# A change to a kernel

A Trainium2 kernel in Tile. Each change is traced through the code before it is run; then its result is given, and at the end why.

## The inputs

From the reference program:

~~~python
D_MODEL = 1024
BATCH = 1
SEQ = 512
DEPTH = 1
GRID_W = 64
CTX_LEN = 256
D_MIX = D_MODEL
GLA_WIDTH = D_MIX // 2
POOL_WIDTH = D_MIX - GLA_WIDTH
GLA_HEADS = 4
GLA_DV = GLA_WIDTH // GLA_HEADS
GLA_DK = GLA_DV // 2
GLA_QK = GLA_HEADS * GLA_DK
GATE_RANK = 16
GATE_NORMALIZER = 16.0
GLA_CHUNK = 64
POOL_GROUPS = 4
POOL_GC = POOL_WIDTH // POOL_GROUPS
POOL_WINDOWS = (2, 4, 8, 16)
N_EXPERTS = 32
TOP_K = 4
D_FF = D_MODEL
SWIGLU_LIMIT = 7.0
SWIGLU_ALPHA = 1.702
EXPERT_BLOCK = 128
N_MOD = 6
EPS = 1e-6
D_IN = 2 * GLA_QK + 2 * GLA_WIDTH + 2 * GATE_RANK + POOL_WIDTH
SPLIT_POINTS = (GLA_QK, 2 * GLA_QK, 2 * GLA_QK + GLA_WIDTH, 2 * GLA_QK + 2 * GLA_WIDTH,
                2 * GLA_QK + 2 * GLA_WIDTH + GATE_RANK, 2 * GLA_QK + 2 * GLA_WIDTH + 2 * GATE_RANK)
CHUNK = 64
D_MIX_2 = D_MODEL
N_GROUPS = 4
GW = D_MIX_2 // N_GROUPS
HEAD_DIM = 64
N_HEADS_GROUP = GW // HEAD_DIM
ATTN_LEFT_CHUNKS = 8
N_BAND = ATTN_LEFT_CHUNKS + 1
REL_CLIP = 256
NEG_INF = -1e30
def setup_inputs(seed=0):
    out = dict(first_inputs(seed))
    for name, value in second_inputs(seed + 1).items():
        if name != "x":
            out[name + "_2"] = value
    return out
def setup_inputs(seed=0):
    import zlib
    import numpy as np
    out = dict(_drawn_inputs(seed))
    spreads = {}
    factors = {'norm_mix_w': 3.553,
     'gla_norm_w': 6.421,
     'b_router': 20.713,
     'b_gu': 33.716,
     'b_down': 39.03,
     'attn_rel_bias_2': 2.909,
     'rwkv_w2_2': 4.448,
     'rwkv_a0_2': 2.799,
     'rwkv_ln_b_2': 5.35,
     'lru_ba_2': 64.0,
     'lru_bx_2': 41.637,
     'norm_mlp_w': 8.0}
    for name, (base, spread) in spreads.items():
        noise = np.random.default_rng([zlib.crc32(name.encode()), seed]).standard_normal(out[name].shape)
        drawn = base * np.exp(spread * noise) if base else spread * noise
        out[name] = __import__('jax').numpy.asarray(drawn.astype(out[name].dtype))
    for name, factor in factors.items():
        out[name] = (out[name] * factor).astype(out[name].dtype)
    return out
~~~

## The kernel

This version passes the check below. Parts that the changes do not touch are left out, as marked.

~~~python
from collections import deque
from contextlib import ExitStack
import numpy as np
import concourse.bass as bass
import concourse.tile as tile
from concourse import mybir
from concourse._compat import with_exitstack
F32 = mybir.dt.float32
F32R = mybir.dt.float32r
F16 = mybir.dt.float16
BF16 = mybir.dt.bfloat16
I32 = mybir.dt.int32
# ... lines 13 to 16 left out
PSUM = bass.MemoryType.PSUM
DRAM = bass.MemoryType.DRAM
P = 128
T = 512
D = 1024
KD = D // P
NT = T // P
TC = 256
NTC = TC // P
TA = T + TC
NE = 32
FF = 1024
# ... lines 29 to 34 stand in the diff
WIN2_ORDER = (2560, 2048, 1792, 2304, 768, 1536, 1024, 1280, 0, 256, 512, 2688, 2944)
SMALLS = [
    ("cvec", 16), ("b_ada", 48), ("norm_mix_w", 8), ("b_gk", 4), ("gla_norm_w", 1), ("pool_scale", 4),
    ("lb_logits", 2), ("hgrn_norm", 2), ("mu", 7), ("w0", 2), ("a0", 2),
    ("k_k", 2), ("k_a", 2), ("r_k", 2), ("ln_w", 2), ("ln_b", 2), ("conv_w", 8), ("conv_b", 2), ("ba", 2),
# ... lines 40 to 56 left out
CONSTS2 = [(f"lv{l}", 64) for l in LEVELS] + [("m_lt", 64), ("m_le", 64), ("blk", 128)]
# ... lines 58 to 63 left out
def shape_consts2():
# ... lines 65 to 71 left out
    c["blk"] = np.arange(128)[:, None] // 64 == np.arange(128)[None, :] // 64
    return np.ascontiguousarray(np.concatenate([np.asarray(c[n], np.float32) for n, _ in CONSTS2], axis=1))
# ... lines 74 to 81 left out
    same = (s // 64) == (t // 64)
# ... lines 83 to 94 left out
def pool_consts():
    rows, cols = T // 64, 64
    out = np.zeros((4, T, T), np.float32)
    def one(n, w):
        pos = np.arange(n)
        lo = w // 2
# ... lines 101 to 107 left out
        mc, cc = one(cols, w)
# ... lines 109 to 111 left out
def smalls_layout(i):
    def cm(v):
# ... lines 114 to 138 left out
class Ring:
    def __init__(self, nc):
        self.nc = nc
        self.free, self.live, self.limit = deque(), deque(), {}
        self.plan, self.tiles, self.issued = [], {}, 0
    def extend(self, pool, n, prefix=None):
        self.limit[id(pool)] = prefix
        for _ in range(n):
# ... lines 147 to 149 left out
    def fill(self):
        while self.issued < len(self.plan) and self.free:
            pool = self.free.popleft()
            key, shape, src = self.plan[self.issued]
# ... lines 154 to 156 left out
            t = pool.tile(shape, F32, tag="ring", name=f"w_{self.issued}")
# ... lines 158 to 161 left out
    def get(self, key):
        self.fill()
        return self.tiles[key]
    def done(self, n=1):
        for _ in range(n):
# ... lines 167 to 170 left out
def tile_blocks(ctx, tc, A, out, taps=None, stop=None):
    nc = tc.nc
    V, S, G, PE = nc.vector, nc.scalar, nc.gpsimd, nc.tensor
    uid = [0]
    def tl(pool, shape, dt=F32, tag=None, bufs=None):
        uid[0] += 1
        kw = {}
        if bufs is not None:
            kw["bufs"] = bufs
        return pool.tile(shape, dt, tag=tag, name=f"{tag}_{uid[0]}", **kw)
# ... lines 181 to 183 left out
    def mm(o, l, r, start, stop):
        PE.matmul(o, l, r, start=start, stop=stop, skip_group_check=True)
    def rsqrt(pool, y, x, scale, eps, n):
        m = tl(pool, [P, n], F32, "rsq_m", 2)
        V.tensor_scalar(m, x, scale, eps, op0=ALU.mult, op1=ALU.add)
        h = tl(pool, [P, n], I32, "rsq_h", 2)
        V.tensor_scalar(h, m.bitcast(I32), 1, None, op0=ALU.arith_shift_right)
# ... lines 191 to 199 left out
    ringp = ctx.enter_context(tc.tile_pool(name="ringp", bufs=NRING, side="right"))
# ... lines 201 to 212 left out
    def SM(n, j=None):
        a, b = SOFF[n]
        return sm[:, a:b] if j is None else sm[:, a + j:a + j + 1]
    ring = Ring(nc)
    ring.extend(ringp, NRING)
    crp = ctx.enter_context(ExitStack())
    prp = crp.enter_context(tc.tile_pool(name="prp", bufs=NFIRST, side="right", reuse_waits="tile"))
# ... lines 220 to 267 left out
    def split(pool, src, tag, bufs, shape=None):
        shape = list(shape or src.shape)
        hi = tl(pool, shape, F32R, tag + "h", bufs)
        lo = tl(pool, shape, F32R, tag + "l", bufs)
        S.copy(hi, src)
        V.tensor_tensor(lo, src, hi.bitcast(F32), op=ALU.subtract)
        return hi, lo
# ... lines 275 to 277 left out
    with ExitStack() as c1:
        ps = c1.enter_context(tc.tile_pool(name="ps1", bufs=8, space=PSUM))
        def bank(shape=None, bufs=None):
            return tl(ps, shape or [P, 512], F32, "bank")
        def ada_rest(pool, rows, half):
# ... lines 283 to 296 left out
            for q in range(4):
                pq = bank()
                mm(pq, ones, acc[:, q * 512:(q + 1) * 512], True, True)
                hs = slice((q % 2) * 512, (q % 2) * 512 + 512)
# ... lines 301 to 306 left out
        with ExitStack() as c2:
            with ExitStack() as c3:
                px = c3.enter_context(tc.tile_pool(name="px", bufs=1, side="right", reuse_waits="tile"))
# ... lines 310 to 320 left out
                for i in range(6):
                    junk = tl(pn, [P, D], BF16, "junk", 2)
                    src = xt[:, i, :] if i < NT else ct[:, i - NT, :]
# ... lines 324 to 341 left out
                for i in range(6):
                    src = xt[:, i, :] if i < NT else ct[:, i - NT, :]
# ... lines 344 to 358 left out
                pg = c2.enter_context(tc.tile_pool(name="pg", bufs=1, reuse_waits="tile"))
# ... lines 360 to 370 left out
                def wblk(a, w):
                    hi = tl(px, [P, KD, 256], F32R, "wbh", 2)
                    lo = tl(px, [P, KD, 256], F32R, "wbl", 2)
                    src = ring.get(("win", a))
# ... lines 375 to 399 left out
                hi, lo = wblk(256, 256)
                for b in range(2):
                    cm_gemm(hi, lo, b * P, XC, lambda acc, t0, n, b=b: S.copy(qk[f"k{b}"][:, t0:t0 + n], acc[:, :n]))
                for half in range(2):
                    hi, lo = wblk(512 + 256 * half, 256)
                    tm_gemm(hi, lo, [4, 5, 0, 1, 2, 3],
                            lambda acc, i, half=half: S.copy(vt[:, i, half * 256:half * 256 + 256], acc[:, :256]))
                hi, lo = wblk(0, 256)
# ... lines 408 to 410 left out
                hi, lo = wblk(1536, 128)
                cm_gemm(hi, lo, 0, XC, lambda acc, t0, n: S.copy(r_sb[:, t0:t0 + n], acc[0:32, :n]))
                for half in range(2):
                    hi, lo = wblk(1568 + 256 * half, 256)
                    tm_gemm(hi, lo, range(NT),
                            lambda acc, i, half=half: S.copy(plt[:, i, half * 256:half * 256 + 256], acc[:, :256]))
                for half in range(2):
                    hi, lo = wblk(1024 + 256 * half, 256)
# ... lines 419 to 429 left out
            pmix = c1.enter_context(tc.tile_pool(name="pmix", bufs=1, side="right", reuse_waits="tile"))
            mix = tl(pmix, [P, KD, T], F32, "mix")
            with tc.tile_pool(name="ppool", bufs=1, reuse_waits="tile") as pq_:
# ... lines 433 to 445 left out
            pl = c2.enter_context(tc.tile_pool(name="pl", bufs=1, reuse_waits="tile"))
# ... lines 447 to 451 left out
            for j in range(4):
                e = tl(pl, [P, TA], F32, f"cum{j}", 1)
                m = tl(pl, [P, TA], F32, "gm", 4)
                for (t0, n) in ((0, T), (T, TC)):
                    pz = bank()
# ... lines 457 to 472 left out
            at = [tl(pl, [P, NT, P], F32, f"at{dr}", 1) for dr in range(2)]
# ... lines 474 to 476 left out
            for pr in range(2):
                for j in (pr, 2 + pr):
# ... lines 479 to 487 left out
                    qi = tl(pl, [P, T], F32, "qi", 3)
                    dm = tl(pl, [P, T], F32, "gt2", 2)
                    kl = tl(pl, [P, TA], F32, "gm", 4)
# ... lines 491 to 502 left out
                    klt = tl(pl, [P, 6, P], F32, "klt", 2)
# ... lines 504 to 536 left out
                for hh in range(2):
                    h = 2 * pr + hh
                    rw = slice(hh * 64, hh * 64 + 64)
# ... lines 540 to 547 left out
                    po = bank()
                    first = True
                    for i in range(NT):
# ... lines 551 to 553 left out
                        first = False
# ... lines 555 to 560 left out
                    sq = tl(pl, [P, T], F32, "gt2", 2)
# ... lines 562 to 569 left out
        prow = c1.enter_context(tc.tile_pool(name="prow", bufs=1, side="right", reuse_waits="tile"))
# ... lines 571 to 574 left out
        with tc.tile_pool(name="pada", bufs=1, reuse_waits="tile") as pada:
# ... lines 576 to 580 left out
        prt = cr.enter_context(tc.tile_pool(name="prt", bufs=1, reuse_waits="tile"))
# ... lines 582 to 596 left out
        with tc.tile_pool(name="pwo", bufs=1, reuse_waits="tile") as pw:
# ... lines 598 to 629 left out
            for i in range(NT):
# ... lines 631 to 659 left out
                nm = tl(pw, [P, 1], F32, "nm", 2)
# ... lines 661 to 694 left out
            cmx = tl(pw, [P, 4], F32, "cmx")
# ... lines 696 to 703 left out
    with ExitStack() as c1:
        prg = c1.enter_context(tc.tile_pool(name="prg", bufs=NMOE, side="right", reuse_waits="tile"))
        ring.extend(prg, NMOE, ("gu", "dn"))
        pe = c1.enter_context(tc.tile_pool(name="pe", bufs=1, reuse_waits="tile"))
        ps = c1.enter_context(tc.tile_pool(name="ps2", bufs=1, space=PSUM, reuse_waits="tile"))
# ... lines 709 to 712 left out
        for n in range(3):
            braw = tl(pe, [P, FF], F32, "yout", 2)[0:NE]
            src = A["b_gu"][:, n * FF:(n + 1) * FF] if n < 2 else A["b_down"]
# ... lines 716 to 724 left out
        def tr_bank(shape=None):
# ... lines 726 to 817 left out
    with tc.If(nr > 0):
        with tc.tile_pool(name="pov", bufs=1) as pv, tc.tile_pool(name="psv", bufs=1, space=PSUM) as pz:
            pmc = tl(pv, [P, NE, NT], F16, "pmc")
            V.tensor_copy(pmc, pm16)
            with tc.For_i(0, nr, 1):
                V.tensor_scalar(pmc, pmc, -float(P), None, op0=ALU.add)
                with tc.For_i(0, NE, 1) as ev:
# ... lines 825 to 850 left out
                    def turned(src, tag):
                        t = tl(pv, [P, KD, P], F32, tag)
                        for hf in range(2):
# ... lines 854 to 857 left out
                            S.copy(t[:, hf * 4:hf * 4 + 4, :], p4.rearrange("p (k c) -> p k c", c=P))
                        return t
                    xT = turned(xg, "xT")
                    pgu = tl(pz, [P, 2 * FF], F32, "pgu")
# ... lines 862 to 878 left out
                    pdn = tl(pz, [P, D], F32, "pdn")
# ... lines 880 to 891 left out
    if True:
        if stop == "moe":
            for nm, t_ in (("y", y_dram),):
                if taps and nm in taps:
                    nc.sync.dma_start(taps[nm], t_)
            return
    x2_dram = tl(dram, [T, D], F32, "x2_dram")
    cgo = ctx.enter_context(ExitStack())
# ... lines 900 to 905 stand in the diff
    hl_ = tl(phT, [P, KD, T], F32R, "h2l")
    def transposed(pool, bank, src, dst_h, dst_l, i):
        ts = slice(i * P, (i + 1) * P)
        for hf in range(2):
            pt = bank()
            for k in range(4):
                PE.transpose(pt[:, k * P:(k + 1) * P], src[:, (hf * 4 + k) * P:(hf * 4 + k + 1) * P], ident)
            p3 = pt.rearrange("p (k c) -> p k c", c=P)
            ks = slice(hf * 4, hf * 4 + 4)
            S.copy(dst_h[:, ks, ts], p3)
            V.tensor_tensor(dst_l[:, ks, ts], p3, dst_h[:, ks, ts].bitcast(F32), op=ALU.subtract)
    with tc.tile_pool(name="pf", bufs=1, reuse_waits="tile") as pf, \
            tc.tile_pool(name="psf", bufs=1, space=PSUM, reuse_waits="tile") as psf:
# ... lines 919 to 922 left out
        for i in range(NT):
# ... lines 924 to 946 left out
            transposed(pf, lambda: tl(psf, [P, 512], F32, "tr", 4), t, hh_, hl_, i)
    tap("h2h", hh_.bitcast(F32))
    tap("h2l", hl_.bitcast(F32))
# ... lines 950 to 952 left out
    ck = ctx.enter_context(ExitStack())
    pk = ck.enter_context(tc.tile_pool(name="pk", bufs=1, reuse_waits="tile"))
# ... lines 955 to 959 left out
    def C2(n):
        return cs2[:, COFF2[n][0]:COFF2[n][1]]
# ... lines 962 to 964 left out
        return ap.rearrange("p (n c) -> p n c", c=P)
    def hs(hh):
        return slice(hh * 64, hh * 64 + 64)
# ... lines 968 to 980 stand in the diff
    pwb = cwb.enter_context(tc.tile_pool(name="pwb", bufs=1, side="right", reuse_waits="tile"))
    prx = ctx.enter_context(ExitStack())
    pr = prx.enter_context(tc.tile_pool(name="prw", bufs=1, reuse_waits="tile"))
    def gemms():
        blocks = []
        for a in WIN2_ORDER:
            w = 128 if a == 2560 else 256
            for b in range(w // P):
# ... lines 989 to 1008 stand in the diff
            yield
    def received(cb, acc):
        if 14 <= cb < 21:
            j = cb - 14
# ... lines 1013 to 1019 stand in the diff
            gin[cb] = x
        elif cb in (21, 22):
            x = tl(pgo, [P, T + 3], F32, f"in{cb}")
            G.memset(x[:, 0:3], 0.0)
            S.copy(x[:, 3:T + 3], acc)
            gin[cb] = x
        else:
# ... lines 1027 to 1029 left out
            else:
                S.copy(t, acc)
            gin[cb] = t
    KAPPA = float(np.exp(-0.5))
# ... lines 1034 to 1042 stand in the diff
        bs = slice(b * P, (b + 1) * P)
        if b == 0:
            lora = tl(pw, [P, 256], F32, "lora")
            nc.scalar.dma_start(lora, A["lora"])
            gin["lora"] = lora
            S.activation(lo[0:32], lo[0:32], AF.Tanh)
            S.activation(lo[64:128], lo[64:128], AF.Sigmoid)
        lora = gin["lora"]
        sg, av = wide("sg"), wide("av")
        pz = bk()
        mm(pz, lora[0:32, bs], lo[0:32, :], True, True)
        S.activation(sg, pz, AF.Sigmoid, bias=SM("w0", b))
# ... lines 1055 to 1064 stand in the diff
        cs3 = c64(cs)
        V.tensor_tensor(phi[:, 0:7], cs3[:, 0:7, 63], cs3[:, 0:7, 31], op=ALU.subtract)
        V.tensor_tensor(phi[:, 0:7], phi[:, 0:7], cs3[:, 1:8, 31], op=ALU.add)
        S.activation(phi[:, 0:7], phi[:, 0:7], AF.Exp, scale=-KAPPA)
        ep = wide("ep")
        V.tensor_tensor(c64(ep), cs3, cs3[:, :, 31:32].broadcast_to([P, 8, 64]), op=ALU.subtract)
        V.tensor_tensor(sg, ep, sg, op=ALU.subtract)
        S.activation(sg, sg, AF.Exp, scale=-KAPPA)
        S.activation(cs, ep, AF.Exp, scale=KAPPA)
        S.activation(ep, ep, AF.Exp, scale=-KAPPA)
        while 16 + b not in gin:
            yield
        k_ = gin[16 + b]
        kk, sq = wide("kk"), wide("sq")
        S.mul(kk, k_, SM("k_k", b))
        S.activation(sq, kk, AF.Square)
        pz = bk([P, NT, 2])
        for i in range(NT):
            mm(pz[:, i], sq[:, i * P:(i + 1) * P], C2("blk")[:, 0:P:64], True, True)
        n8, r8 = tl(pw, [P, 8], F32, "n8", 2), tl(pw, [P, 8], F32, "r8", 2)
        V.tensor_scalar(n8, pz.rearrange("p n h -> p (n h)"), 1e-24, None, op0=ALU.max)
        rsqrt(pw, r8, n8, 1.0, 0.0, 8)
        yield
        V.tensor_scalar(sq, av, -1.0, SM("k_a", b), op0=ALU.add, op1=ALU.mult)
        k2 = k_
        V.scalar_tensor_tensor(k2, sq, 1.0, k_, op0=ALU.add, op1=ALU.mult)
        kt = wide("kt")
        V.tensor_tensor(kt, k2, cs, op=ALU.mult)
# ... lines 1093 to 1100 stand in the diff
                mm(pz[hs(hh), i * P:(i + 1) * P], r8[:, 2 * i + hh:2 * i + hh + 1].broadcast_to([P, 64]), ident, True, True)
        V.tensor_tensor(kk, kk, pz, op=ALU.mult)
        ar = tl(pw, [P, NT, 2, P], F32, "ar", 1)
        V.scalar_tensor_tensor(ar[:, :, 0, :], t128(kk), -1.0, t128(sg), op0=ALU.mult, op1=ALU.mult)
        V.tensor_tensor(ar[:, :, 1, :], t128(r_), t128(ep), op=ALU.mult)
        V.tensor_tensor(kk, kk, av, op=ALU.mult)
        bt = wide("bt")
        V.tensor_tensor(bt, kk, cs, op=ALU.mult)
        yield
        lb = tl(pw, [P, 2, NT, 3, 64], F32, "lb", 1)
        lk = tl(pw, [P, 2, NT, 2, 64], F32, "lk", 1)
        m2 = cs2[:, COFF2["m_lt"][0]:COFF2["m_le"][1]].rearrange("p (z c) -> p z c", z=2)
        for src, dst in ((bt, lb), (kt, lk)):
            pl4 = [bk([P, NT, 2, 64]) for _ in range(2)]
            for i in range(NT):
                for cc in range(2):
                    for hh in range(2):
                        mm(pl4[hh][hs(cc), i], src[hs(hh), i * P + cc * 64:i * P + cc * 64 + 64],
                           ar[hs(hh), i, :, hs(cc)], True, True)
# ... lines 1120 to 1123 left out
        ktm, vtm = (tl(pw, [P, NT, P], F32, n, 1) for n in ("ktm", "vtm"))
        while 18 + b not in gin:
            yield
        v_ = gin[18 + b]
        for n, src in enumerate((None, bt, kt, v_)):
            pt = bk()
            for i in range(NT):
                PE.transpose(pt[:, i * P:(i + 1) * P], ar[:, i, 0, :] if n == 0 else src[:, i * P:(i + 1) * P], ident)
            if n == 2:
                S.copy(ktm, t128(pt))
            elif n == 3:
                S.copy(vtm, t128(pt))
            else:
                pv = pt.rearrange("p (n h c) -> p h n c", h=2, c=64)
                for hh in range(2):
# ... lines 1139 to 1153 stand in the diff
                for cc in range(2):
                    mm(o[hs(cc), n], l[hs(cc), n], r[hs(cc), n], True, True)
        def nxt(l):
            nl = sq8("tA")
            V.tensor_tensor(nl, nab, lvl(l), op=ALU.mult)
            return nl
        xt_ = sq8("kt")
        V.tensor_tensor(xt_, nab, lvl(1), op=ALU.mult)
        V.tensor_tensor(xt_, xt_, C("id64").unsqueeze(1).broadcast_to([P, 8, 64]), op=ALU.add)
        nl = nxt(2)
        pt = bk([P, 8, 64])
        for n in range(8):
            for cc in range(2):
                mm(pt[hs(cc), n], xt_[hs(cc), n], C("id64")[hs(cc)], True, True)
        x_ = sq8("bt")
        S.copy(x_, pt)
        yield
        for l in (2, 4, 8, 16, 32):
            pu = bk([P, 8, 64])
            each(pu, nl, x_)
            us = sq8("tA")
            S.copy(us, pu)
# ... lines 1176 to 1178 left out
            py = bk([P, 8, 64])
            each(py, us, xt_)
            if l < 32:
                px_ = bk([P, 8, 64])
# ... lines 1183 to 1186 left out
        every = [(hh, i, cc) for i in range(NT) for hh in range(2) for cc in range(2)]
        pg_ = bk([P, 2, NT, 64])
        for hh, i, cc in every:
            mm(pg_[hs(cc), hh, i], lk[hs(cc), hh, i, 0], vtm[hs(cc), i, hs(hh)], True, True)
        S.copy(rr[:, :, :, 64:128], pg_)
        yield
        xv = xt_.rearrange("p (h n) c -> p h n c", h=2)
        pw2 = [bk([P, NT, P]) for _ in range(2)]
        for hh, i, cc in every:
            mm(pw2[hh][hs(cc), i], xv[hs(cc), hh, i], rr[hs(cc), hh, i], True, True)
        wu = tl(pw, [P, 2, NT, P], F32, "wu", 1)
        for hh in range(2):
            S.copy(wu[:, hh], pw2[hh])
        yield
# ... lines 1201 to 1223 stand in the diff
        py0 = bk([P, 2, NT, 64])
# ... lines 1225 to 1231 stand in the diff
            pc_ = bk([P, 64])
            for hh in range(2):
                mm(pc_[hs(hh)], gt[hs(hh), c // 2, c % 2], ms[hs(hh), c // 2, c % 2], True, True)
            V.scalar_tensor_tensor(ms[:, (c + 1) // 2, (c + 1) % 2], pc_, phi[:, c:c + 1], hp[:, c // 2, c % 2],
                                   op0=ALU.mult, op1=ALU.add)
            yield
        pyi = [bk([P, NT, 64]) for _ in range(2)]
        for hh, i, cc in every:
# ... lines 1240 to 1245 stand in the diff
        V.tensor_reduce(s8, y8, axis=AX.X, op=ALU.add)
        V.tensor_scalar(s8, s8, 1.0 / 64, None, op0=ALU.mult)
        V.tensor_tensor(y8, y8, s8.unsqueeze(2).broadcast_to([P, 8, 64]), op=ALU.subtract)
        sq = sq8("tA")
        S.activation(sq, y8, AF.Square)
        v8, r8 = tl(pw, [P, 8], F32, "n8", 2), tl(pw, [P, 8], F32, "r8", 2)
        V.tensor_reduce(v8, sq, axis=AX.X, op=ALU.add)
        rsqrt(pw, r8, v8, 1.0 / 64, 64e-5, 8)
        V.tensor_tensor(y8, y8, r8.unsqueeze(2).broadcast_to([P, 8, 64]), op=ALU.mult)
        yield
        pt = bk()
        for i in range(NT):
# ... lines 1258 to 1264 stand in the diff
        G.memset(lg_w, 0.0)
        for n in range(4):
            nc.scalar.dma_start(lg_w[hs(n % 2), n // 2, 0, hs(n % 2)], A["lru_wa_2"][n])
            nc.scalar.dma_start(lg_w[hs(n % 2), n // 2, 1, hs(n % 2)], A["lru_wx_2"][n])
        sp_ = tl(pw, [P, 4], F32, "sp_")
        S.activation(sp_[:, 0:2], SM("lam"), AF.Abs)
        S.activation(sp_[:, 0:2], sp_[:, 0:2], AF.Exp, scale=-1.0)
        S.activation(sp_[:, 0:2], sp_[:, 0:2], AF.Ln, bias=1.0)
        V.tensor_scalar(sp_[:, 2:4], SM("lam"), -1.0, 0.0, op0=ALU.mult, op1=ALU.max)
        V.tensor_tensor(sp_[:, 0:2], sp_[:, 0:2], sp_[:, 2:4], op=ALU.add)
        V.tensor_scalar(sp_[:, 0:2], sp_[:, 0:2], -8.0, None, op0=ALU.mult)
        for b in range(2):
            while 23 + b not in gin:
                yield
            x, g = gin[21 + b], gin[23 + b]
            cv, gr, gi, em = (tl(pw, [P, T], F32, n, 1) for n in ("cv", "gr", "gi", "em"))
            V.tensor_scalar(cv, x[:, 0:T], SM("conv_w", b), SM("conv_b", b), op0=ALU.mult, op1=ALU.add)
            for j in range(1, 4):
                V.scalar_tensor_tensor(cv, x[:, j:j + T], SM("conv_w", 2 * j + b), cv, op0=ALU.mult, op1=ALU.add)
            yield
            for z, (dst, bias) in enumerate(((gr, "ba"), (gi, "bx"))):
                pz = ba()
                mm(pz, lg_w[:, b, z, :], cv, True, True)
                S.activation(dst, pz, AF.Sigmoid, bias=SM(bias, b))
# ... lines 1289 to 1309 left out
    def hgrn(pw, lead):
        while 11 not in gin:
            yield
        lbt = tl(pw, [P, 8], F32, "lbt")
        lgt = SM("lb_logits")
        V.tensor_tensor(lbt[:, 0:2], lgt, lgt, op=ALU.subtract)
# ... lines 1316 to 1318 left out
        V.tensor_tensor(lbt[:, 2:4], lbt[:, 0:2], lbt[:, 0:2], op=ALU.subtract)
        V.tensor_scalar(lbt[:, 4:6], lbt[:, 2:4], 0.0, None, op0=ALU.max)
        V.tensor_scalar(lbt[:, 6:8], lbt[:, 4:6], -1.0, 1.0, op0=ALU.mult, op1=ALU.add)
        def wide(nm, bufs=1):
            return tl(pw, [P, T], F32, nm, bufs)
# ... lines 1324 to 1330 stand in the diff
            V.tensor_scalar(e2, e2, 3e38, lbt[:, 4 + b:5 + b], op0=ALU.min, op1=ALU.mult)
            e1s.append(e1)
            e2s.append(e2)
        for b in range(2):
            pt = ba()
            for i in range(NT):
                PE.transpose(pt[:, i * P:(i + 1) * P], gin[10 + b][:, i * P:(i + 1) * P], ident)
            S.copy(gin[10 + b], pt)
        yield
        for b in range(2):
            S.activation(e1s[b], e1s[b], AF.Ln, bias=1.0)
            S.activation(e2s[b], e2s[b], AF.Ln, bias=1.0)
# ... lines 1343 to 1349 stand in the diff
            S.activation(ky, ky, AF.Exp)
            V.tensor_tensor_scan(f, C("scan0")[:, 0:T], cm, 0.0, op0=ALU.mult, op1=ALU.add)
            S.mul(ky, ky, lbt[:, 6 + b:7 + b])
            cms.append(f)
            kys.append(ky)
            yield
        every = [(z, i, r) for i in range(NT) for z in range(2) for r in range(2)]
        def pair(b):
# ... lines 1358 to 1367 stand in the diff
                qv = q.rearrange("p (n h c) -> p n h c", h=2, c=l)
                nb = T // (2 * l)
                ref = cv[:, :, 0, l - 1:l].broadcast_to([P, nb, l])
                V.tensor_tensor(zv[:, :, 0], ref, cv[:, :, 0], op=ALU.subtract)
                V.tensor_tensor(zv[:, :, 1], cv[:, :, 1], ref, op=ALU.subtract)
# ... lines 1373 to 1375 left out
                return z, z, C2(f"lv{l}")
            nxt = ky, q, C("id64")
            for l in LEVELS + (None,):
                lk, rq, mk = nxt
                for z, i, hh in every:
                    cc = z ^ hh
                    sl = slice(i * P + cc * 64, i * P + cc * 64 + 64)
                    mm(bank[hs(cc), z, i], lk[hs(hh), sl], rq[hs(hh), sl], True, True)
# ... lines 1384 to 1386 left out
                mk = mk.bitcast(I32).unsqueeze(1).broadcast_to([P, NT, 64])
                for z in range(2):
                    V.copy_predicated(atb[:, z], mk, bank[:, z])
# ... lines 1390 to 1396 stand in the diff
            S.activation(kl, kl, AF.Exp)
            V.tensor_tensor(kl, kl, ky, op=ALU.mult)
# ... lines 1399 to 1405 stand in the diff
            S.copy(klt, t128(pt))
            yield
# ... lines 1408 to 1418 stand in the diff
                    for hh in range(2):
# ... lines 1420 to 1426 stand in the diff
                V.scalar_tensor_tensor(sv[:, (c + 1) // 2, (c + 1) % 2], sv[:, c // 2, c % 2], dec[:, c:c + 1],
                                       u[:, c // 2, c % 2], op0=ALU.mult, op1=ALU.add)
            yield
            for z, i, hh in every:
                cc = z ^ hh
                sl = slice(i * P + cc * 64, i * P + cc * 64 + 64)
                mm(bank[hs(cc), z, i], qi[hs(hh), sl], sv[hs(hh), i, cc], True, True)
            for z in range(2):
                for cc in range(2):
                    V.tensor_tensor(oh_[hs(cc), z ^ cc], bank[hs(cc), z], oh_[hs(cc), z ^ cc], op=ALU.add)
# ... lines 1437 to 1443 stand in the diff
            V.tensor_tensor(o8, o8, r8.unsqueeze(2).broadcast_to([P, 8, 64]), op=ALU.mult)
            yield
            pt = ba()
            for i in range(NT):
                PE.transpose(pt[:, i * P:(i + 1) * P], o[:, i].rearrange("p h c -> p (h c)"), ident)
            g = gin[12 + b]
            V.scalar_tensor_tensor(g, pt, SM("hgrn_norm", b), g, op0=ALU.mult, op1=ALU.mult)
# ... lines 1451 to 1453 left out
        for _ in range(lead):
            next(one)
            yield
        live = [one, two]
        while live:
            for g in list(live):
# ... lines 1460 to 1473 stand in the diff
            yield
        todo = [(i, h) for i in range(NT) for h in range(4)]
# ... lines 1476 to 1482 stand in the diff
            nm = tl(pw, [P, 3], F32, "anm", 3)
            V.tensor_reduce(nm[:, 0:1], s_[:, :n], axis=AX.X, op=ALU.max)
            V.tensor_scalar(nm[:, 0:1], nm[:, 0:1], -1.0, None, op0=ALU.mult)
            S.activation(s_[:, :n], s_[:, :n], AF.Exp, bias=nm[:, 0:1], accum_out=nm[:, 1:2])
            V.reciprocal(nm[:, 2:3], nm[:, 1:2])
            live[i, h] = s_, nm
        scores(0, 0)
        ya = None
        for t, (i, h) in enumerate(todo):
            if t + 1 < len(todo):
                scores(*todo[t + 1])
# ... lines 1494 to 1506 stand in the diff
                ya = tl(pw, [P, 256], F32, "ya", 2)
# ... lines 1508 to 1514 stand in the diff
                    S.copy(gin[z][:, i * P:(i + 1) * P], pt[:, z])
                    mixt[z] = gin[z]
    def together(*gens):
        gens = list(gens)
        while gens:
            for g in list(gens):
                for _ in range(g[1]):
                    if next(g[0], StopIteration) is StopIteration:
                        gens.remove(g)
                        break
    def first(a, rate, others):
        n = 0.0
        for _ in a:
            n += 1.0
            while n >= rate:
                n -= rate
                for o in others:
                    next(o, None)
# ... lines 1533 to 1547 stand in the diff
    if stop == "mixers":
        for k in range(KD):
            if taps:
                nc.sync.dma_start(taps["mix2"][:, k], mixt[k])
        return
    ps = ctx.enter_context(tc.tile_pool(name="ps4", bufs=8, space=PSUM, reuse_waits="tile"))
    def bk(shape=None):
        return tl(ps, shape or [P, 512], F32, "b", 8)
    with ExitStack() as c1:
        pmh = c1.enter_context(tc.tile_pool(name="pmh", bufs=1, reuse_waits="tile"))
        mh = tl(pmh, [P, KD, T], F32R, "m2h")
        ml = tl(pmh, [P, KD, T], F32R, "m2l")
        for k in range(KD):
            S.copy(mh[:, k, :], mixt[k])
            V.tensor_tensor(ml[:, k, :], mixt[k], mh[:, k, :].bitcast(F32), op=ALU.subtract)
        h3h, h3l = mh, ml
        cgo.close()
        po_ = c1.enter_context(tc.tile_pool(name="po", bufs=1, reuse_waits="tile"))
        x3 = tl(po_, [P, NT, D], F32, "x3")
        with tc.tile_pool(name="pp", bufs=1, reuse_waits="tile") as pw:
# ... lines 1568 to 1573 left out
            for nh in range(2):
                for j in range(2):
                    wo.append(split(pw, ring.get(("wout2", nh, j)), "w2o", 4))
                    ring.done()
            def project(i):
                ts = slice(i * P, (i + 1) * P)
                acc = [bk() for _ in range(2)]
# ... lines 1581 to 1614 left out
        pm = c1.enter_context(tc.tile_pool(name="pm", bufs=1, reuse_waits="tile"))
# ... lines 1616 to 1618 left out
        for q in range(NQ):
            dh = tl(pm, [P, 4, T], F32R, "dh", 2)
            dl = tl(pm, [P, 4, T], F32R, "dl", 2)
            for z in range(2):
                src = ring.get(("w1", q, z))
# ... lines 1624 to 1638 left out
            for z in range(2):
                src = ring.get(("w2", q, z))
# ... lines 1641 to 1695 left out
~~~

## The check

Each version is built for the chip and then run in the instruction-level simulator with its race detector on. The run must end, and the outputs must be finite and agree with the reference within bounds. A version can fail by a data race, a semaphore race, a deadlock, NaN or inf, wrong values, a read of memory that it has not written, or a refusal by the build. The simulator fills memory that was never written with NaN and refuses most reads of bytes that still belong to an earlier tile. Tile gives a tile its slot at its first write; tiles of one tag take their slots in the order in which the code first writes them, while other ready work may be reordered; a deadlock over slots is found when the kernel is built. The race detector takes semaphore waits and drains, with what follows from them, as order. Queue order serves between TensorE's matmuls and transposes, except in the row-tile case below; on another engine it does not order a compute instruction's write after an earlier compute instruction's read, whatever the distance. It also counts as data races, when nothing orders them, two engines on one PSUM bank and 32-partition quadrant, reads included; two matmuls from different row tiles of one tiling mode into one bank and quadrant; and two Pool instructions in which different Q7 cores both read or both write the same 16 partitions, the cores being counted from each operand's start partition. A wait on an engine's compute instruction covers its earlier compute instructions. Most reads of SBUF or PSUM bytes last written under another tensor's name are refused, padding included.

## Change 1, to the kernel above

~~~diff
--- before.py
+++ after.py
@@ -29,6 +29,7 @@
 NRING = 2
 NFIRST = 4
 GEMM_RATE = 1.5
+NTA = 5
 NEX = NE
 NMOE = 10
 NHI = 3
@@ -900,6 +901,7 @@
     pgo = cgo.enter_context(tc.tile_pool(name="pgo", bufs=1, side="right", reuse_waits="tile"))
     cmx = ctx.enter_context(ExitStack())
     phg = cmx.enter_context(tc.tile_pool(name="phg", bufs=1, side="right", reuse_waits="tile"))
+    patn = cmx.enter_context(tc.tile_pool(name="patn", bufs=1, side="right", reuse_waits="tile"))
     cph = ctx.enter_context(ExitStack())
     phT = cph.enter_context(tc.tile_pool(name="phT", bufs=1, side="right", reuse_waits="tile"))
     hh_ = tl(phT, [P, KD, T], F32R, "h2h")
@@ -968,13 +970,13 @@
     psm = ctx.enter_context(ExitStack())
     ps = psm.enter_context(tc.tile_pool(name="ps3", bufs=1, space=PSUM, reuse_waits="tile"))
     def bk(shape=None):
-        return tl(ps, shape or [P, 512], F32, "r", 3)
+        return tl(ps, shape or [P, 512], F32, "r", 2)
     pgm = ctx.enter_context(ExitStack())
     psg = pgm.enter_context(tc.tile_pool(name="psg", bufs=1, space=PSUM, reuse_waits="tile"))
     def bg(shape=None):
         return tl(psg, shape or [P, 512], F32, "g", 2)
     def ba(shape=None):
-        return tl(ps, shape or [P, 512], F32, "a", 1)
+        return tl(ps, shape or [P, 512], F32, "a", 2)
     psA = tl(ps, [P, 2, 2, 256], F32, "h", 1)
     gin = {}
     cwb = ctx.enter_context(ExitStack())
@@ -989,20 +991,34 @@
                 blocks.append((a, b, b == w // P - 1))
         def prepared(n):
             a, b, last = blocks[n]
-            h, l = split(pwb, ring.get(("win2", a))[:, :, b * P:(b + 1) * P], "wb", 2)
+            src = ring.get(("win2", a))
+            r = []
+            for z in range(2):
+                r.append(split(pwb, src[:, 4 * z:4 * z + 4, b * P:(b + 1) * P], "wb", 3))
+                yield r
             if last:
                 ring.done()
-            return h, l
-        cur = prepared(0)
+        def halves():
+            for n in range(len(blocks)):
+                yield from prepared(n)
+        ahead = halves()
+        queue = deque()
+        def more():
+            r = next(ahead, None)
+            if r is not None:
+                queue.append(r[-1])
+        more()
+        more()
         for n, (a, b, _) in enumerate(blocks):
-            h, l = cur
             acc = bg()
             for k in range(KD):
-                mm(acc, h[:, k, :], hh_[:, k, :], k == 0, False)
-                mm(acc, h[:, k, :], hl_[:, k, :], False, False)
-                mm(acc, l[:, k, :], hh_[:, k, :], False, k == KD - 1)
-                if k == 1 and n + 1 < len(blocks):
-                    cur = prepared(n + 1)
+                if k % 4 == 0:
+                    h, l = queue.popleft()
+                mm(acc, h[:, k % 4, :], hh_[:, k, :], k == 0, False)
+                mm(acc, h[:, k % 4, :], hl_[:, k, :], False, False)
+                mm(acc, l[:, k % 4, :], hh_[:, k, :], False, k == KD - 1)
+                if k % 4 == 1:
+                    more()
                 if k % 2 and k < KD - 1:
                     yield
             received(a // P + b, acc)
@@ -1013,7 +1029,7 @@
             pc = tl(pr, [P, T + 1], F32, "pc", 2)
             G.memset(pc[:, 0:1], 0.0)
             S.copy(pc[:, 1:T + 1], acc)
-            d = tl(pr, [P, T], F32, "tA", 6)
+            d = tl(pr, [P, T], F32, "tA", NTA)
             V.tensor_tensor(d, pc[:, 0:T], pc[:, 1:T + 1], op=ALU.subtract)
             x = tl(pr, [P, T], F32, f"xs{j}")
             V.scalar_tensor_tensor(x, d, SM("mu", j), pc[:, 1:T + 1], op0=ALU.mult, op1=ALU.add)
@@ -1034,9 +1050,9 @@
     def rwkv(b):
         pw = pr
         def wide(nm):
-            if nm in ("bt", "kt", "bv", "gv"):
+            if nm in ("bt", "kt"):
                 return tl(pw, [P, T], F32, nm, 1)
-            return tl(pw, [P, T], F32, "tA", 6)
+            return tl(pw, [P, T], F32, "tA", NTA)
         while 20 not in gin:
             yield
         lo = gin[20]
@@ -1055,10 +1071,6 @@
         pz = bk()
         mm(pz, lora[32:64, bs], lo[32:64, :], True, True)
         S.activation(av, pz, AF.Sigmoid, bias=SM("a0", b))
-        gv = wide("gv")
-        pz = bk()
-        mm(pz, lora[64:128, bs], lo[64:128, :], True, True)
-        S.copy(gv, pz)
         cs = wide("cs")
         V.tensor_tensor_scan(cs, C("scan0")[:, 0:T], sg, 0.0, op0=ALU.mult, op1=ALU.add)
         phi = tl(pw, [P, 8], F32, "phi", 2)
@@ -1093,8 +1105,6 @@
         while 14 + b not in gin:
             yield
         r_ = gin[14 + b]
-        bv = wide("bv")
-        V.scalar_tensor_tensor(bv, r_, SM("r_k", b), k2, op0=ALU.mult, op1=ALU.mult)
         pz = bk()
         for i in range(NT):
             for hh in range(2):
@@ -1139,15 +1149,11 @@
                     S.copy(rr[:, hh, :, 0:64] if n == 0 else lb[:, hh, :, 2, :], pv[:, hh])
             if n == 1:
                 yield
-        pz = bk()
-        mm(pz, C2("blk"), bv, True, True)
-        V.tensor_tensor(bv, pz, v_, op=ALU.mult)
-        S.activation(bv, bv, AF.Identity, bias=SM("ln_b", b))
         nab = lb.rearrange("p h n z c -> p (h n) z c")[:, :, 0, :]
         def lvl(l):
             return C2(f"lv{l}").unsqueeze(1).broadcast_to([P, 8, 64])
         def sq8(nm, bufs=1):
-            t = tl(pw, [P, T], F32, nm, 6 if nm == "tA" else bufs)
+            t = tl(pw, [P, T], F32, nm, NTA if nm == "tA" else bufs)
             return t.rearrange("p (n c) -> p n c", c=64)
         def each(o, l, r):
             for n in range(8):
@@ -1201,23 +1207,23 @@
         pyg = [bk([P, NT, 2, 64]) for _ in range(2)]
         for hh, i, cc in every:
             mm(pyg[cc][hs(hh), i], wu[hs(cc), hh, i, 0:64], lb[hs(cc), hh, i, 1:3], True, True)
-        phh = [bk([P, NT, 64]) for _ in range(2)]
-        for hh, i, cc in every:
-            mm(phh[cc][hs(hh), i], lb[hs(cc), hh, i, 2], wu[hs(cc), hh, i, 64:128], True, False)
-            mm(phh[cc][hs(hh), i], ktm[hs(cc), i, hs(hh)], vtm[hs(cc), i, hs(hh)], False, True)
-        yrt = tl(pw, [P, NT, P], F32, "tA", 6)
-        gt = tl(pw, [P, NT, 2, 64], F32, "tA", 6)
+        yrt = tl(pw, [P, NT, P], F32, "tA", NTA)
+        gt = tl(pw, [P, NT, 2, 64], F32, "tA", NTA)
         hp = tl(pw, [P, NT, 2, 64], F32, "bt", 1)
         ms = tl(pw, [P, NT, 2, 64], F32, "kt", 1)
         id4 = C("id64").unsqueeze(1).broadcast_to([P, NT, 64])
         ph2 = phi.rearrange("p (n z) -> p n z", z=2)
         for cc in range(2):
             V.tensor_tensor(gt[:, :, cc], pyg[cc][:, :, 1], id4, op=ALU.add)
+            V.tensor_tensor(yrt[:, :, hs(cc)], pyg[cc][:, :, 0], ar[:, :, 1, hs(cc)], op=ALU.add)
+        phh = [bk([P, NT, 64]) for _ in range(2)]
+        for hh, i, cc in every:
+            mm(phh[cc][hs(hh), i], lb[hs(cc), hh, i, 2], wu[hs(cc), hh, i, 64:128], True, False)
+            mm(phh[cc][hs(hh), i], ktm[hs(cc), i, hs(hh)], vtm[hs(cc), i, hs(hh)], False, True)
+        for cc in range(2):
             n1 = NT - cc
             V.tensor_tensor(hp[:, 0:n1, cc], phh[cc][:, 0:n1], ph2[:, 0:n1, cc:cc + 1].broadcast_to([P, n1, 64]),
                             op=ALU.mult)
-        for cc in range(2):
-            V.tensor_tensor(yrt[:, :, hs(cc)], pyg[cc][:, :, 0], ar[:, :, 1, hs(cc)], op=ALU.add)
         V.memset(ms[:, 0, 0], 0.0)
         V.tensor_copy(ms[:, 0, 1], hp[:, 0, 0])
         yield
@@ -1225,7 +1231,7 @@
         for hh, i, cc in every:
             mm(py0[hs(cc), hh, i], lb[hs(cc), hh, i, 1], wu[hs(cc), hh, i, 64:128], True, False)
             mm(py0[hs(cc), hh, i], lk[hs(cc), hh, i, 1], vtm[hs(cc), i, hs(hh)], False, True)
-        y = tl(pw, [P, NT, 2, 64], F32, "tA", 6)
+        y = tl(pw, [P, NT, 2, 64], F32, "tA", NTA)
         yh = y.rearrange("p n h c -> p h n c")
         S.copy(yh, py0)
         for c in range(1, 7):
@@ -1240,6 +1246,13 @@
             mm(pyi[hh][hs(cc), i], yrt[hs(hh), i, hs(cc)], ms[hs(hh), i, cc], True, True)
         for hh in range(2):
             V.tensor_tensor(y[:, :, hh], pyi[hh], y[:, :, hh], op=ALU.add)
+        yield
+        bv = wide("bv")
+        V.scalar_tensor_tensor(bv, r_, SM("r_k", b), k2, op0=ALU.mult, op1=ALU.mult)
+        pz = bk()
+        mm(pz, C2("blk"), bv, True, True)
+        V.tensor_tensor(bv, pz, v_, op=ALU.mult)
+        S.activation(bv, bv, AF.Identity, bias=SM("ln_b", b))
         yield
         y8 = y.rearrange("p n h c -> p (n h) c")
         s8 = tl(pw, [P, 8], F32, "n8", 2)
@@ -1258,7 +1271,9 @@
             PE.transpose(pt[:, i * P:(i + 1) * P], y[:, i].rearrange("p h c -> p (h c)"), ident)
         m = mixt[4 + b]
         V.scalar_tensor_tensor(m, pt, SM("ln_w", b), bv, op0=ALU.mult, op1=ALU.add)
-        V.tensor_tensor(m, m, gv, op=ALU.mult)
+        pz = bk()
+        mm(pz, lora[64:128, bs], lo[64:128, :], True, True)
+        V.tensor_tensor(m, pz, m, op=ALU.mult)
         yield
     def lru(pw):
         lg_w = tl(pw, [P, 2, 2, P], F32, "lg_w")
@@ -1324,7 +1339,7 @@
         cms, kys, e1s, e2s = [], [], [], []
         for b in range(2):
             f = gin[8 + b]
-            e1, e2 = wide("e1", 2), wide("e2", 2)
+            e1, e2 = wide(f"hz{b}", 2), wide(f"hz{b}", 2)
             S.activation(e1, f, AF.Abs)
             S.activation(e1, e1, AF.Exp, scale=-1.0)
             S.activation(e2, f, AF.Exp, scale=-1.0)
@@ -1343,7 +1358,7 @@
         yield
         for b in range(2):
             f, e1, e2 = gin[8 + b], e1s[b], e2s[b]
-            cm, ky = wide("cm", 2), wide("ky", 2)
+            cm, ky = wide(f"cm{b}"), wide(f"ky{b}")
             V.scalar_tensor_tensor(cm, f, 0.0, e1, op0=ALU.min, op1=ALU.subtract)
             V.tensor_tensor(ky, cm, f, op=ALU.subtract)
             V.tensor_tensor(cm, cm, e2, op=ALU.add)
@@ -1358,10 +1373,10 @@
             q, cm, ky = gin[6 + b], cms[b], kys[b]
             itm = t128(gin[10 + b])
             bank = psA[:, :, b].rearrange("p z (n c) -> p z n c", c=64)
-            atb = tl(pw, [P, 2, NT, 64], F32, "hat", 2)
+            atb = tl(pw, [P, 2, NT, 64], F32, f"hat{b}", 1)
             G.memset(atb, 0.0)
             def scaled(l):
-                z = tl(pw, [P, T], F32, "hz", 4)
+                z = wide(f"hz{b}", 2)
                 zv = z.rearrange("p (n h c) -> p n h c", h=2, c=l)
                 cv = cm.rearrange("p (n h c) -> p n h c", h=2, c=l)
                 kv = ky.rearrange("p (n h c) -> p n h c", h=2, c=l)
@@ -1390,7 +1405,7 @@
                 if l != LEVELS[-1]:
                     yield
             cm3 = c64(cm)
-            qi, kl = wide("e1", 2), wide("e2", 2)
+            qi, kl = wide(f"hz{b}", 2), wide(f"hz{b}", 2)
             S.activation(qi, cm, AF.Exp)
             V.tensor_tensor(qi, qi, q, op=ALU.mult)
             V.tensor_tensor(c64(kl), cm3[:, :, 63:64].broadcast_to([P, 8, 64]), cm3, op=ALU.subtract)
@@ -1399,7 +1414,7 @@
             dec = tl(pw, [P, 8], F32, "hdec", 2)
             S.activation(dec, cm3[:, :, 63], AF.Exp)
             yield
-            klt = tl(pw, [P, NT, P], F32, "cm", 2)
+            klt = tl(pw, [P, NT, P], F32, f"cm{b}", 1)
             pt = ba()
             for i in range(NT):
                 PE.transpose(pt[:, i * P:(i + 1) * P], kl[:, i * P:(i + 1) * P], ident)
@@ -1408,11 +1423,11 @@
             pa = ba([P, 2, NT, 64])
             for z, i, cc in every:
                 mm(pa[hs(cc), z ^ cc, i], atb[hs(cc), z, i], itm[hs(cc), i, hs(z ^ cc)], True, True)
-            o = wide("ky", 2).rearrange("p (n h c) -> p n h c", h=2, c=64)
+            o = gin[8 + b].rearrange("p (n h c) -> p n h c", h=2, c=64)
             oh_ = o.rearrange("p n h c -> p h n c")
             S.copy(oh_, pa)
             yield
-            u = tl(pw, [P, NT, 2, 64], F32, "hz", 4)
+            u = tl(pw, [P, NT, 2, 64], F32, f"hat{b}", 1)
             for cc in range(2):
                 pu = ba([P, NT, 64])
                 for i in range(NT):
@@ -1420,7 +1435,7 @@
                         mm(pu[hs(hh), i], klt[hs(cc), i, hs(hh)], itm[hs(cc), i, hs(hh)], True, True)
                 S.copy(u[:, :, cc], pu)
                 yield
-            sv = tl(pw, [P, NT, 2, 64], F32, "hz", 4)
+            sv = tl(pw, [P, NT, 2, 64], F32, f"ky{b}", 1)
             V.memset(sv[:, 0, 0], 0.0)
             V.tensor_copy(sv[:, 0, 1], u[:, 0, 0])
             for c in range(1, 7):
@@ -1437,7 +1452,7 @@
             yield
             o8 = o.rearrange("p n h c -> p (n h) c")
             s8, r8 = tl(pw, [P, 8], F32, "hs8", 2), tl(pw, [P, 8], F32, "hr8", 2)
-            sq = wide("e1", 2).rearrange("p (n c) -> p n c", c=64)
+            sq = wide(f"hat{b}").rearrange("p (n c) -> p n c", c=64)
             S.activation(sq, o8, AF.Square)
             V.tensor_reduce(s8, sq, axis=AX.X, op=ALU.add)
             rsqrt(pw, r8, s8, 1.0 / 64, 1e-6, 8)
@@ -1460,14 +1475,14 @@
                 if next(g, StopIteration) is StopIteration:
                     live.remove(g)
                 yield
-    def attn(pw, bt):
+    def attn(pw):
         strip = tl(pw, [P, 4, T], F32, "strip")
         nc.scalar.dma_start(strip, A["relb"])
         G.memset(strip[0:64, :, 448:512], -1e30)
         while 5 not in gin:
             yield
         for z in range(2):
-            pt = bt()
+            pt = ba()
             for i in range(NT):
                 PE.transpose(pt[:, i * P:(i + 1) * P], gin[4 + z][:, i * P:(i + 1) * P], ident)
             S.copy(gin[4 + z], pt)
@@ -1476,7 +1491,7 @@
         live = {}
         def scores(i, h):
             n = (i + 1) * P
-            pS = bt()
+            pS = ba()
             mm(pS[:, :n], gin[h // 2][hs(h % 2), i * P:(i + 1) * P], gin[2 + h // 2][hs(h % 2), 0:n], True, True)
             s_ = tl(pw, [P, T], F32, "asc", 2)
             V.scalar_tensor_tensor(s_[:, :n], pS[:, :n], 0.125, strip[:, h, T - n:T], op0=ALU.mult, op1=ALU.add)
@@ -1494,13 +1509,13 @@
             yield
             s_, nm = live.pop((i, h))
             n = (i + 1) * P
-            pt = bt()
+            pt = ba()
             for j in range(i + 1):
                 PE.transpose(pt[:, j * P:(j + 1) * P], s_[:, j * P:(j + 1) * P], ident)
-            eT = tl(pw, [P, T], F32, "aeT", 2)
+            eT = tl(pw, [P, T], F32, "aeT", 1)
             S.copy(eT[:, :n], pt[:, :n])
             yield
-            po = bt([P, 64])
+            po = ba([P, 64])
             for j in range(i + 1):
                 mm(po, eT[:, j * P:(j + 1) * P], gin[4 + h // 2][:, j * P + (h % 2) * 64:j * P + (h % 2) * 64 + 64], j == 0, j == i)
             if h == 0:
@@ -1508,7 +1523,7 @@
             S.activation(ya[:, h * 64:h * 64 + 64], po, AF.Copy, scale=nm[:, 2:3])
             yield
             if h == 3:
-                pt = bt([P, 2, P])
+                pt = ba([P, 2, P])
                 for z in range(2):
                     PE.transpose(pt[:, z], ya[:, z * P:(z + 1) * P], ident)
                 for z in range(2):
@@ -1533,15 +1548,13 @@
     def both():
         yield from rwkv(0)
         yield from rwkv(1)
-    rw, hg = both(), hgrn(phg, 0)
-    first(gemms(), GEMM_RATE, (rw, hg, hg))
+    rw, hg, at = both(), hgrn(phg, 0), attn(patn)
+    first(gemms(), GEMM_RATE, (rw, hg, at))
     cwb.close()
     cph.close()
     pgm.close()
-    with tc.tile_pool(name="patn", bufs=1, side="right", reuse_waits="tile") as patn, \
-            tc.tile_pool(name="plru", bufs=1, side="right", reuse_waits="tile") as plru, \
-            tc.tile_pool(name="pst", bufs=1, space=PSUM, reuse_waits="tile") as pst:
-        together((rw, 1), (hg, 2), (attn(patn, lambda shape=None: tl(pst, shape or [P, 512], F32, "t", 2)), 1), (lru(plru), 1))
+    with tc.tile_pool(name="plru", bufs=1, side="right", reuse_waits="tile") as plru:
+        together((rw, 1), (hg, 2), (at, 1), (lru(plru), 1))
     cmx.close()
     prx.close()
     psm.close()
~~~

### Trace

1. Hunks in order.
   - `NTA = 5` is a new constant.
   - Pool `patn` now opens before `phT`, right side.
   - PSUM tag "r" goes 3→2 and "a" goes 1→2.
   - `prepared` now splits half blocks, [P,4,128] each, tag "wb" 2→3, fed through `halves`, `more` and `queue`.
   - `received`: `d` stays in tag "tA", bufs 6→5.
   - `rwkv.wide`: "bv" and "gv" lose their own tags, and all but bt and kt go to "tA" with 5.
   - The `gv` block at the head is removed, `bv` is moved late, and its product moves with it.
   - `sq8`, `yrt`, `gt`, `y`: 6→5. `phh` is moved after the `pyg` reads.
   - The gate matmul is moved to the end and read straight from PSUM.
   - hgrn: tags become `hz{b}`, `cm{b}`, `ky{b}`, `hat{b}`, and `o` lives in `gin[8 + b]`.
   - attn: uses `ba`, and "aeT" goes 2→1.
   - Driver: attn runs beside the gemms, and pool `pst` is gone.

2. PSUM count. `psA` is [P,2,2,256] F32, 4096 bytes, so two banks. With r 2 + a 2 + h 2 + g 2 the sum is 8 of 8. After `pgm.close()` no new PSUM pool opens until `psm.close()`, so the banks fit.

3. SBUF growth. `patn` adds strip 8 KiB, asc 4, aeT 2 and ya 2, so 16 KiB plus small ones. Savings: wb falls from 2·2·4 = 16 to 3·2·2 = 12 KiB; hgrn falls from 14 tiles of 2 KiB to 10, saving 8; rwkv drops gv, bv and one tA, saving 6. That is 18 against 16. The total cannot be formed from the printed lines, but the sum does not grow where these pools coexist.

4. Weight halves. Is a fourth "wb" pair ever alive? Two `more()` calls make A and B. Block 0, k=0 pops A; k=1 makes C, so three are live. k=4 pops B; k=5 makes D, whose slot needs A's readers, the matmuls of k=0..3, issued earlier. The same holds in a middle block. At the last block `more` gets None after the generator resumes past its last yield and reaches `ring.done()`. Contraction index `k % 4` with `hh_[:, k, :]` matches slice `4 * z`. This closes.

5. Tag "r" with 2. Are three `bk` tiles needed at once? `pl4` is two and both are read before the next. `pyg` is two, and the `gt` and `yrt` additions read both before `phh` is written. In the level loop, `pu` is copied to `us` before `py` and `px_` form a pair. `pyi` is two. The last gate `pz` follows `pt`, which `scalar_tensor_tensor` reads. Lines 1176-1178 and 1183-1186 are left out; nothing printed exceeds two.

6. Tag "tA" with 5. How many are live in rwkv(0)? In code order:
   - `sg, av = wide("sg"), wide("av")`: `sg` is last read by `V.scalar_tensor_tensor(ar[:, :, 0, :], t128(kk), -1.0, t128(sg), ...)`; `av` by `V.tensor_tensor(kk, kk, av, ...)`.
   - `cs = wide("cs")`: last read by `V.tensor_tensor(bt, kk, cs, ...)`.
   - `ep = wide("ep")`: last read by `V.tensor_tensor(ar[:, :, 1, :], t128(r_), t128(ep), ...)`.
   - `kk, sq = wide("kk"), wide("sq")`: `kk` lives to `bt`; `sq` is first written by `S.activation(sq, kk, AF.Square)`.

   So at the first write of `sq`, sg, av, cs, ep and kk hold five slots and `sq` is the sixth. The old constant was 6, exactly this count. gv had its own tag before, so its removal frees no "tA" slot.

7. Can reordered work release one of the five before `sq` is written?
   - `kk`: read by `sq` itself, so no.
   - `sg`: its last reader needs `kk` after `V.tensor_tensor(kk, kk, pz, ...)`, whose `pz` comes from `r8`, from `n8`, from the matmul of `sq`. No.
   - `av`: read by `V.tensor_scalar(sq, av, ...)`. No.
   - `cs`: `kt` needs `k2`, computed from `sq`; `bt` comes later still. No.
   - `ep`: its reader needs only `r_ = gin[14 + b]` and the slot of `ar`. This is the one candidate.

8. When is `gin[14]` made? WIN2_ORDER gives column blocks 20, then 16, 17, then 14, 15. Each block yields 4 times (k=1, 3, 5, end). With rate 1.5, rwkv steps at gemm yields 2, 3, 5, 6, 8, 9, and so on.
   - `gin[20]` exists before yield 4. At yield 5 rwkv issues sg, av, cs and ep, then stops at `while 16 + b not in gin`.
   - `gin[16]` exists before yield 8, so step 8 issues kk and sq.
   - Block 14 is the fourth block, received before yield 16.

   `received(14, ...)` writes `d = tl(pr, [P, T], F32, "tA", NTA)` and then `x` from `d`. That `d` is a "tA" tile written after `sq` in code, and tiles of one tag get first writes in code order. So `gin[14]` waits for `d`, which stands behind `sq`; `sq` waits for `ep`; `ep` waits for `gin[14]`. The cycle is closed, with no dependence on timing.

9. Could an earlier `d` have altered this? `d` of 20 and 16 are released by their `x` writes and hold nothing. `d` of 17 comes after `sq` too and is stuck likewise. All lines that allocate and read these six tiles are printed, so no hidden release remains.

10. Remaining places, briefly.
    - hgrn: `cms.append(f)` makes `cm` in the pair `gin[8 + b]`, so `cm{b}` is free for `klt` once the scan has read it. `o` overwrites `gin[8 + b]` after `dec` and `kl` have read it. `u` takes `hat{b}` after the `pa` matmuls, `sv` takes `ky{b}` after `kl`, and `sq` takes `hat{b}` after `u`. `hz{b}` never needs three at once.
    - attn: `pS` is read at once and `eT` is read by `po` before the next `eT`; `asc` holds two.
    - Late gate: `V.tensor_tensor(m, pz, m)` has one PSUM input, which the Trainium skill's PSUM page allows.
    - Late `bv`: `r_`, `k2` and `v_` are gin tiles, still held.

11. Weighing. Values, banks and the new hgrn tags come out clean. The one fault is the "tA" count: six tiles must be live at once and five slots exist, on every schedule. Slots are allotted when the kernel is built, so the build should find this before anything runs. The forecast is a slot deadlock at the first write of `sq` in rwkv(0).

Verdict before the run: it deadlocks (chance of passing: 4 in 100).

### Result

The version deadlocked.

~~~text
DeadlockException: Deadlock detected!
Tile pc_2741_14435 (needed by I-14436, InstMemset from kernel.py::1030) is waiting for a slot of tag 'pc' of pool 'prw' (bufs=2); all of that tag's slots are held by pc_2718_14317, pc_2726_14357.
Tile tA_2704_14251 (needed by I-14253, InstActivation from kernel.py::1092) is waiting for a slot of tag 'tA' of pool 'prw' (bufs=5); all of that tag's slots are held by tA_2691_14201, tA_2692_14202, tA_2695_14209, tA_2697_14215, tA_2703_14250.
Tile g_2759_14521 (needed by I-14522, InstMatmult from kernel.py::186) is waiting for a slot of tag 'g' of pool 'psg' (bufs=2); all of that tag's slots are held by g_2729_14364, g_2746_14462.
Tile wbh_2768_14582 (needed by I-14584, InstTensorCopy from kernel.py::273) is waiting for a slot of tag 'wbh' of pool 'pwb' (bufs=3); all of that tag's slots are held by wbh_2747_14469, wbh_2752_14490, wbh_2760_14530.
Tile w_427_14755 (needed by I-14756, InstDMACopy from kernel.py::159) is waiting for a slot of tag 'ring' of pool 'ringp' (bufs=2); all of that tag's slots are held by w_425_14371, w_426_14528.
If the tiles on a line above must be live at the same time, raise bufs= for their tag or give some of them another tag.
  line 1705, in kernel: with tile.TileContext(nc) as tc:
~~~

## Trying a fix

Steps 6 to 8 found it: `tA_2704` at line 1092 is `sq`; its five holders, `tA_2691` to `tA_2703`, are `sg`, `av`, `cs`, `ep` and `kk`. With `NTA = 5`, `sq` can take another tag, and `received` be given one slot released before `gin[14]`. Tag "bt" stands idle until `bt`.

~~~diff
--- before.py
+++ after.py
@@ -1088,5 +1088,5 @@
             yield
         k_ = gin[16 + b]
-        kk, sq = wide("kk"), wide("sq")
+        kk, sq = wide("kk"), wide("bt")
         S.mul(kk, k_, SM("k_k", b))
         S.activation(sq, kk, AF.Square)
@@ -1103,7 +1103,4 @@
         kt = wide("kt")
         V.tensor_tensor(kt, k2, cs, op=ALU.mult)
-        while 14 + b not in gin:
-            yield
-        r_ = gin[14 + b]
         pz = bk()
         for i in range(NT):
@@ -1113,4 +1110,7 @@
         ar = tl(pw, [P, NT, 2, P], F32, "ar", 1)
         V.scalar_tensor_tensor(ar[:, :, 0, :], t128(kk), -1.0, t128(sg), op0=ALU.mult, op1=ALU.mult)
+        while 14 + b not in gin:
+            yield
+        r_ = gin[14 + b]
         V.tensor_tensor(ar[:, :, 1, :], t128(r_), t128(ep), op=ALU.mult)
         V.tensor_tensor(kk, kk, av, op=ALU.mult)
~~~

`sq` is last read by `k2`, before `bt` takes its slot, so tag "bt" keeps one buffer and no space is added. With the wait moved below `ar[:, :, 0, :]`, `sg` is released first and each `d` finds a slot while `av`, `cs`, `ep` and `kk` stay held. In `rwkv(1)`, `sq` waits for `hp`, whose readers stand earlier. A second slot fault in left-out lines, hidden until now, is the remaining risk; a pass is likely. Chance of passing: 83 in 100.

The patched version passed the check.

The pass shows that the two edits together break the slot cycle; the patched version was not run on a chip, and neither edit was run alone. It cures the fault: `NTA = 5` and the rest of the change stand, and no buffer is added. What it gives up: in `rwkv(1)`, `sq` now waits for the readers of `hp`, which holds the single "bt" slot. No other printed place shows the same slip.

## Why change 1 failed

The rule: tiles of one tag are first written in code order, as the check's text says, and a slot frees only after its tile's last use.

Before the change the sixth "tA" slot took `sq`. Its last reader, the line that computes `k2`, needs no `gin[14]`, so that slot was free again before the next `d` in `received` asked for one.

On a chip. The build stops while the instructions are being ordered, so no program exists and nothing reaches a chip.

The trace in hindsight. The forecast was right, and by the real cause: steps 6 to 8 decided it. Recounting the block order 20, 16, 17, 14 and the rwkv steps at gemm yields 2, 3, 5, 6, 8, 9 agrees with the trace, as do 18 KiB saved against 16 added. Step 5 rested partly on left-out lines. The failed build left the output values open; the pass of the patched version, which keeps the rest of the change, bears out these, the PSUM count of step 2 and the SBUF total behind step 3. No second fault showed.

To carry over. When a change lowers `bufs` for a shared tag, or adds tiles to it, count the tiles live at each first write. Then check whether the reader that would free one needs a result produced through the waiting tile or a later tile of the same tag, including tiles written by another interleaved generator.
